# A change to a kernel

A Trainium2 kernel in raw Bass. Each change is traced through the code before it is run; then its result is given, and at the end why.

## The inputs

From the reference program:

~~~python
D_MODEL = 1024
BATCH = 1
SEQ = 256
DEPTH = 1
EPS = 1e-6
ROPE_THETA = 10000.0
Q_BLOCK = 128
A_HEADS = 8
A_HEAD_DIM = 64
A_WIDTH = A_HEADS * A_HEAD_DIM
MOBA_BLOCK = 256
MOBA_TOPK = 3
B_HEADS = 8
B_NOPE = 64
B_ROPE = 32
B_QK = B_NOPE + B_ROPE
B_V = 64
B_Q_RANK = 384
B_KV_RANK = 256
B_WIDTH = B_HEADS * B_V
D_FF = 4 * D_MODEL
IN_SPLITS = (A_WIDTH, A_WIDTH, A_WIDTH, B_Q_RANK, B_KV_RANK, B_ROPE, D_MODEL, D_MODEL)
IN_WIDTH = sum(IN_SPLITS)
kernel_name = "hybrid_gated_moba_mla_block"
_drawn_inputs = setup_inputs
def setup_inputs(seed: int = 0) -> dict:
    key = jax.random.key(seed)
    ks = jax.random.split(key, 15)
    def dense(k, fan_in, shape):
        return jax.random.normal(k, shape, jnp.float32) * fan_in ** -0.5
    def gain(k, shape):
        return 1.0 + 0.02 * jax.random.normal(k, shape, jnp.float32)
    return {
        "x": jax.random.normal(ks[0], (BATCH, SEQ, D_MODEL), jnp.float32),
        "g_mix": gain(ks[1], (DEPTH, D_MODEL)),
        "w_in": dense(ks[2], D_MODEL, (DEPTH, D_MODEL, IN_WIDTH)),
        "b_gate": 0.02 * jax.random.normal(ks[3], (DEPTH, 2, D_MODEL), jnp.float32),
        "g_cq": gain(ks[4], (DEPTH, B_Q_RANK)),
        "w_q_up": dense(ks[5], B_Q_RANK, (DEPTH, B_Q_RANK, B_HEADS * B_QK)),
        "g_ckv": gain(ks[6], (DEPTH, B_KV_RANK)),
        "w_kv_up": dense(ks[7], B_KV_RANK, (DEPTH, B_KV_RANK, B_HEADS * (B_NOPE + B_V))),
        "w_o_a": dense(ks[8], A_WIDTH, (DEPTH, A_WIDTH, D_MODEL)),
        "w_o_b": dense(ks[9], B_WIDTH, (DEPTH, B_WIDTH, D_MODEL)),
        "w_out": dense(ks[10], D_MODEL, (DEPTH, D_MODEL, D_MODEL)),
        "g_mlp": gain(ks[11], (DEPTH, D_MODEL)),
        "w_ff1": dense(ks[12], D_MODEL, (DEPTH, D_MODEL, D_FF)),
        "w_ff2": dense(ks[13], D_FF, (DEPTH, D_FF, D_MODEL)),
        "g_final": gain(ks[14], (D_MODEL,)),
    }
def setup_inputs(seed=0):
    import zlib
    import numpy as np
    out = dict(_drawn_inputs(seed))
    spreads = {}
    factors = {'g_mix': 8.0, 'b_gate': 8.0, 'g_cq': 8.0, 'g_ckv': 8.0, 'g_mlp': 9.054, 'g_final': 8.278}
    for name, (base, spread) in spreads.items():
        noise = np.random.default_rng([zlib.crc32(name.encode()), seed]).standard_normal(out[name].shape)
        drawn = base * np.exp(spread * noise) if base else spread * noise
        out[name] = jnp.asarray(drawn.astype(out[name].dtype))
    for name, factor in factors.items():
        out[name] = (out[name] * factor).astype(out[name].dtype)
    return out
~~~

## The kernel

This version passes the check below. Parts that the changes do not touch are left out, as marked.

~~~python
from contextlib import ExitStack
import numpy as np
import concourse.bass as bass
from concourse import mybir
F32 = mybir.dt.float32
F32R = mybir.dt.float32r
BF16 = mybir.dt.bfloat16
ALU = mybir.AluOpType
ACT = mybir.ActivationFunctionType
AX_X = mybir.AxisListType.X
P = 128
SEQ, D = 256, 1024
TT = SEQ // P
KT = D // P
A_HEADS, A_DIM = 8, 64
A_WIDTH = A_HEADS * A_DIM
B_HEADS, B_NOPE, B_ROPE, B_V = 8, 64, 32, 64
B_QK = B_NOPE + B_ROPE
Q_RANK, KV_RANK = 384, 256
# ... lines 20 to 26 left out
QUART = 256
HALF = 512
COL_QA, COL_KA, COL_VA = 0, A_WIDTH, 2 * A_WIDTH
COL_CQ = 3 * A_WIDTH
# ... lines 31 to 52 stand in the diff
UNITS = U_FF + 4 * FF_CHUNKS
AHEAD = SLOTS - 1
GROUPS = [(path, t, range(h + odd, h + (8 >> t), 2)) for path in range(2) for t in range(TT)
          for h in range(0, 8, 8 >> t) for odd in range(2)]
NG = len(GROUPS)
PAIRS = NG // 2
SCORE_SLOT = (3, 8, 12, 16, 21, 25)
TURN_SLOT = (7, 11, 15, 20, 24, 28)
VALUE_SLOT = (8, 12, 16, 21, 25, 29)
S_BANK = 4
O_GROUP = [max(g for g in range(NG) if GROUPS[g][:2] == (path, t)) for path in range(2) for t in range(TT)]
# ... lines 64 to 69 stand in the diff
REWARM = 4
X_PARTS = ((0, 0, KT), (1, 0, 4), (1, 4, KT))
G_BANK = 1
GLAT_BANK = 7
TURNED = tuple((t, k) for t in range(TT) for k in range(4))
X_BANK = {(0, 0): 4, (0, 1): 5, (0, 2): 2, (0, 3): 3, (1, 0): 4, (1, 1): 5, (1, 2): 3, (1, 3): 3}
X_COL = {(1, 3): P}
BOTH_BANK = {4: 6, 5: 7, 6: 2, 7: 2}
BOTH_READY = {4: 1, 5: 2, 6: 4, 7: 4}
ROW_BANK = (2, 3, 0, 1)
U_BANK = 4
# ... lines 81 to 94 left out
def hybrid_block(nc, x, g_mix, w_in, b_gate, g_cq, w_q_up, g_ckv, w_kv_up, w_o_a, w_o_b, w_out,
# ... lines 96 to 99 left out
    w_q_v = w_q_up[0].rearrange("(k p) n -> p k n", p=P)
    w_kv_v = w_kv_up[0].rearrange("(k p) n -> p k n", p=P)
# ... lines 102 to 104 left out
    with ExitStack() as ctx:
        def sb(name, shape, dt):
            return ctx.enter_context(nc.sbuf_tensor(name, shape, dt))
        def sem(name):
            return ctx.enter_context(nc.semaphore(name))
        raw = sb("raw", [P, SLOTS, SLOT_W], F32)
        whi = sb("whi", [P, SLOTS, SLOT_W], F32R)
        wlo = sb("wlo", [P, SLOTS, SLOT_W], F32R)
        xs = sb("xs", [P, TT, D], F32)
        xT_hi = sb("xT_hi", [P, KT, SEQ], F32R)
        xT_lo = sb("xT_lo", [P, KT, SEQ], F32R)
        lat_hi = sb("lat_hi", [P, 8, SEQ], F32R)
        lat_lo = sb("lat_lo", [P, 8, SEQ], F32R)
# ... lines 118 to 124 stand in the diff
        ident = sb("ident", [P, P], F32)
        ident_h = sb("ident_h", [P, P], BF16)
        causal = sb("causal", [P, P], BF16)
        warm = sb("warm", [P, P], BF16)
        grow = sb("grow", [KT, P], F32)
# ... lines 130 to 134 left out
        rstd = sb("rstd", [P, RSTD_COLS], F32)
# ... lines 136 to 138 left out
        with ExitStack() as mixer:
            gates = mixer.enter_context(nc.sbuf_tensor("gates", [P, TT, 2 * D], F32))
            v_a = mixer.enter_context(nc.sbuf_tensor("v_a", [P, TT, A_WIDTH], F32))
            v_b = mixer.enter_context(nc.sbuf_tensor("v_b", [P, TT, B_HEADS * B_V], F32))
            qkT_a = mixer.enter_context(nc.sbuf_tensor("qkT_a", [P, 2, 4, SEQ], F32))
# ... lines 144 to 147 left out
        ps = ctx.enter_context(nc.psum_tensor("ps", [P, 8, HALF], F32))
        N_MIX, N_CQ, N_CKV, N_MLP, N_FIN = 0, 2, 4, 6, 8
        R_QA, R_QB = 10, 12
        SSQ_MLP, SSQ_FIN = 6, 10
        cq_rows = gates[:, 1, 0:TT * Q_RANK].rearrange("p (t n) -> p t n", t=TT)
# ... lines 153 to 158 stand in the diff
        t24_hi, t24_lo = ([t[:, p, HALF:3 * HALF] for p in range(2)] for t in (t_hi, t_lo))
        left_hi_of = [lat_hi[:, 4 - 4 * p:8 - 4 * p, :].rearrange("p a b -> p (a b)") for p in range(2)]
        left_lo_of = [lat_lo[:, 4 - 4 * p:8 - 4 * p, :].rearrange("p a b -> p (a b)") for p in range(2)]
        left_raw = [rows[:, 2 * p:2 * p + 2, :].rearrange("p a b -> p (a b)") for p in range(2)]
# ... lines 163 to 179 left out
        raw_landed = [sem(f"raw_landed{s}") for s in range(SLOTS)]
# ... lines 181 to 183 left out
        whi_ready = sem("whi_ready")
        wlo_ready = sem("wlo_ready")
# ... lines 186 to 190 left out
        chunk_done = sem("chunk_done")
        act_read = sem("act_read")
        ssq_done = sem("ssq_done")
# ... lines 194 to 205 stand in the diff
        qk_turned = sem("qk_turned")
        qkT_ready = sem("qkT_ready")
        scored = sem("scored")
# ... lines 209 to 264 left out
        fin_rstd = sem("fin_rstd")
        gfin_ready = sem("gfin_ready")
        fin_part = sem("fin_part")
# ... lines 268 to 277 stand in the diff
                first, n, _ = UNITS_OF[c]
                if first <= u < first + n:
# ... lines 280 to 285 stand in the diff
                return mix_done, 3 + (u - U_OUT) // 2
            return (u_done, 2) if u < U_FF + 2 else (w2_used, u - U_FF - 1)
        def bcast(ap, n):
            return ap.unsqueeze(1).broadcast_to([P, n, ap.shape[-1]])
        def unit_source(u):
            for c in range(CHUNKS):
# ... lines 292 to 304 stand in the diff
            n, k = divmod(u - U_OUT, 2)
            return w_out_v[:, 4 * k:4 * k + 4, n * HALF:(n + 1) * HALF]
        def unit_width(u):
            if u >= U_FF:
# ... lines 309 to 314 stand in the diff
            def load_unit(u):
                s, src = u % SLOTS, unit_source(u)
                dst = raw[:, s, 0:unit_width(u)].rearrange("p (k n) -> p k n", k=src.shape[1])
                if u >= SLOTS:
                    sp.wait_ge(wlo_ready, 2 * (u - SLOTS) + 2)
                sp.dma_start(dst, src).then_inc(raw_landed[s], 16)
            def load_first(u, k0, k1, landed):
                src = unit_source(u)
                dst = raw[:, u, 0:unit_width(u)].rearrange("p (k n) -> p k n", k=src.shape[1])
                sp.dma_start(dst[:, k0:k1, :], src[:, k0:k1, :]).then_inc(landed, 16)
            def load_x(i):
                t, cols = X_PARTS[i][0], slice(X_PARTS[i][1] * P, X_PARTS[i][2] * P)
                sp.dma_start(xs[:, t, cols], x_v[:, t, cols]).then_inc(x_landed[i], 16)
            def ff_slot(j):
                return raw[:, (U_FF + j) % SLOTS, :]
            def load_w1(c, p):
                if c == 1:
                    sp.wait_ge(wlo_ready, 2 * (U_FF + p) + 2)
                else:
                    sp.wait_ge(w1_lo, 2 * (2 * (c - 2) + p) + 2)
                cols = c * HALF + p * 256
# ... lines 336 to 380 left out
            for n in range(2):
                cols = slice(HALF + n * QUART, HALF + (n + 1) * QUART)
# ... lines 383 to 387 left out
        def _(pool):
# ... lines 389 to 402 left out
            pool.dma_start(tab_b[:, :, :, :], rope_b).then_inc(tab_landed, 16)
            n_var = [0]
            n_rstd = [0]
            def inverse_root(src, dst, w, width, rest=EPS):
# ... lines 407 to 410 left out
                pool.tensor_tensor(rstd[:, dst:dst + w], var[:, dst:dst + w], neg_half[:, 0:w],
                                   ALU.pow).then_inc(rstd_done, 1)
                n_rstd[0] += 1
                pool.wait_ge(rstd_done, n_rstd[0])
            def scaled(src, dst, factor):
# ... lines 416 to 429 stand in the diff
                pool.dma_start(gates[:, t, :], b_row.partition_broadcast(P)).then_inc(bias_landed, 16)
            pool.wait_ge(scored, NG // 2)
            pool.dma_start(g_mlp_row, g_mlp[0].partition_broadcast(P)).then_inc(grow_landed, 16)
            pool.dma_start(g_fin_row, g_final.partition_broadcast(P)).then_inc(grow_landed, 16)
            def sum_blocks(c, p):
                s = (U_FF + 2 + p) % SLOTS
                rows_of = w_ff2[0, c * HALF + p * 256:c * HALF + (p + 1) * 256, :].rearrange("(f p) n -> p f n", p=P)
                pool.wait_ge(raw_landed[s], 16 * ((U_FF + 2 + p) // SLOTS + 1 + c))
# ... lines 438 to 442 left out
            for t in range(TT):
                first = ssq[:, SSQ_MLP + 2 * t:SSQ_MLP + 2 * t + 1]
                pool.wait_ge(ssq_done, 6 + 2 * t + 1)
                pool.tensor_scalar(var[:, 10:11], first, 1.0 / D, EPS, ALU.mult, ALU.add).then_inc(var_done, 1)
# ... lines 447 to 460 left out
            pool.tensor_tensor(final_rows[:, 1, 0:HALF], xs[:, 1, 0:HALF], g_fin_row[:, 0:HALF],
                               ALU.mult).then_inc(fin_scaled, 1)
# ... lines 463 to 469 left out
        RSTD_MIX, RSTD_QA, RSTD_CQ, RSTD_QB, RSTD_CKV, RSTD_MLP, RSTD_FIN = 1, 2, 3, 4, 5, 6, 8
        @block.scalar
        def _(act):
            def copy(dst, src, scale=1.0):
                return nc.scalar.activation(dst, src, ACT.Copy, scale=scale)
            def high(u, h):
                s, w = u % SLOTS, unit_width(u) // 2
                if h == 0:
# ... lines 478 to 483 stand in the diff
                high(u, 1)
            def squares(src, n, col, junk):
                nc.scalar.activation(junk, src, ACT.Square, accum_out=ssq[:, col:col + 1]).then_inc(ssq_done, 1)
            def chunk(c, t):
                act.wait_ge(chunk_done, TT * c + t + 1)
# ... lines 489 to 529 stand in the diff
            act.wait_ge(gains_turned, 1)
            copy(gcol[:, 0:KT], ps[:, G_BANK, 0:KT]).then_inc(gcol_ready, 1)
            act.wait_ge(gcol_ready, 1)
            def x_high(t, k):
                act.wait_ge(x_turned, TURNED.index((t, 3 if t and k == 2 else k)) + 1)
                col = X_COL.get((t, k), 0)
# ... lines 536 to 541 left out
            def first_high(k):
                w = slice(k * Q_RANK, (k + 1) * Q_RANK)
                act.wait_ge((k_landed + [raw_landed[0]])[k], 16)
                copy(whi[:, 0, w], raw[:, 0, w]).then_inc(k_high[1] if k == 1 else whi_ready, 1)
# ... lines 546 to 577 left out
            for t in range(TT):
                copy(ckv_rows[:, t, :], chunk(CKV, t)[:, 0:KV_RANK],
                     rstd[:, N_MIX + t:N_MIX + t + 1]).then_inc(lat_rows, 1)
            act.wait_ge(lat_rows, 4)
# ... lines 582 to 585 left out
            copy(gcol[:, KT:KT + 5], ps[:, GLAT_BANK, 0:5]).then_inc(gcol_ready, 1)
            act.wait_ge(gcol_ready, 2)
            for k in range(5):
                if k % 2 == 0:
                    act.wait_ge(latT, k // 2 + 1)
                copy(lat_hi[:, k, :], ps[:, 4 + k // 2, (k % 2) * SEQ:(k % 2 + 1) * SEQ],
                     gcol[:, KT + k:KT + k + 1]).then_inc(latT_hi, 1)
            high_unit(8)
            high_unit(9)
            high_unit(10)
# ... lines 596 to 605 stand in the diff
            qkT_copy(3)
# ... lines 607 to 622 stand in the diff
                act.wait_ge(max_ready, g + 1)
                if g >= 2:
                    act.wait_ge(p_turned, g - 1)
                for i, h in enumerate(heads):
                    cols = slice(i * keys, (i + 1) * keys)
# ... lines 628 to 637 left out
            def oT_high(j):
                path, t = divmod(j, 2)
                act.wait_ge(pv_done, O_GROUP[j] + 1)
                copy(oT_hi[:, path, :, t * P:(t + 1) * P],
                     ps[:, O_BANK, :].rearrange("p (b s) -> p b s", b=4)).then_inc(oT_hi_done, 1)
            def pT_copy(g):
                act.wait_ge(p_turned, g + 1)
# ... lines 645 to 657 stand in the diff
                exps(2 * pair)
                exps(2 * pair + 1)
                high(U_GATE + AHEAD + 1 + pair, 0)
# ... lines 661 to 669 left out
            def turned_high(j, done, ready, t, half, scale=1.0):
                act.wait_ge(done, j + 1)
# ... lines 672 to 787 left out
            def final_act(t, n):
# ... lines 789 to 793 left out
                cols = slice(n * HALF, (n + 1) * HALF)
# ... lines 795 to 813 left out
        @block.vector
        def _(dve):
# ... lines 816 to 821 stand in the diff
            def low_unit(u):
                low(u, 0)
                low(u, 1)
            def chunk(c, t):
# ... lines 826 to 832 stand in the diff
                shape = dict(h=heads)
                a = tmp_a.rearrange("p (h n) -> p h n", **shape)
                b = tmp_b.rearrange("p (h n) -> p h n", **shape)
                cos, sin = bcast(tab[:, 0, t, :], heads), bcast(tab[:, 1, t, :], heads)
                nc.vector.scalar_tensor_tensor(out=a, in0=src, scalar=r, in1=cos, op0=ALU.mult, op1=ALU.mult)
                nc.vector.scalar_tensor_tensor(out=b[:, :, 0:half], in0=src[:, :, half:dim], scalar=r,
                                               in1=sin[:, :, 0:half], op0=ALU.mult, op1=ALU.mult)
                nc.vector.scalar_tensor_tensor(out=b[:, :, half:dim], in0=src[:, :, 0:half], scalar=r,
                                               in1=sin[:, :, half:dim], op0=ALU.mult,
# ... lines 842 to 847 stand in the diff
                    src = chunk(c, t).rearrange("p (h n) -> p h n", h=A_HEADS)
                    col = (N_MIX if c == KA else R_QA) + t
                    slot = 2 * (c - KA) + t
# ... lines 851 to 864 stand in the diff
                nc.vector.scalar_tensor_tensor(out=xT_lo[:, k, rows_of], in0=src, scalar=gcol[:, k:k + 1],
                                               in1=xT_hi[:, k, rows_of].bitcast(F32),
                                               op0=ALU.mult, op1=ALU.subtract).then_inc(xT_lo_done, 1)
            def x_low(t, k):
                col = X_COL.get((t, k), 0)
# ... lines 870 to 874 left out
            def first_low(k):
                w = slice(k * Q_RANK, (k + 1) * Q_RANK)
                dve.wait_ge(*(k_high[k], 1) if k < 2 else (whi_ready, k - 1))
                nc.vector.tensor_tensor(wlo[:, 0, w], raw[:, 0, w], whi[:, 0, w].bitcast(F32),
                                        ALU.subtract).then_inc(k_low if k < 2 else wlo_ready, 1)
            dve.wait_ge(k_landed[0], 16)
            nc.vector.tensor_copy(whi[:, 0, 0:Q_RANK], raw[:, 0, 0:Q_RANK]).then_inc(k_high[0], 1)
# ... lines 882 to 889 left out
            for k in range(4, KT):
                x_low_both(k)
                w = slice((k - 4) * Q_RANK, (k - 3) * Q_RANK)
                dve.wait_ge(*(even_high, k // 2 - 1) if k % 2 == 0 else (whi_ready, k // 2 + 1))
                nc.vector.tensor_tensor(wlo[:, 1, w], raw[:, 1, w], whi[:, 1, w].bitcast(F32),
                                        ALU.subtract).then_inc(even_low if k % 2 == 0 else wlo_ready, 1)
            for u in range(2, 7):
                low_unit(u)
            dve.wait_ge(tab_landed, 32)
            dve.wait_ge(rstd_done, RSTD_MIX)
# ... lines 900 to 907 stand in the diff
                dve.wait_ge(latT_hi, min(k // 2 * 2 + 2, 5))
                nc.vector.scalar_tensor_tensor(out=lat_lo[:, k, :],
                                               in0=ps[:, 4 + k // 2, (k % 2) * SEQ:(k % 2 + 1) * SEQ],
                                               scalar=gcol[:, KT + k:KT + k + 1],
                                               in1=lat_hi[:, k, :].bitcast(F32),
                                               op0=ALU.mult, op1=ALU.subtract).then_inc(latT_lo, 1)
            low_unit(8)
            rotate_a(KA)
            low_unit(9)
            low_unit(10)
            dve.wait_ge(rstd_done, RSTD_QA)
            rotate_a(QA)
# ... lines 920 to 931 stand in the diff
                keys, n = P * (t + 1), len(heads)
                src = ps[:, S_BANK + g % 2, :].rearrange("p (h k) -> p h k", h=n)
                diag = src[:, :, t * P:keys]
                dve.wait_ge(scored, g // 2 + 1)
                nc.vector.tensor_tensor(diag, diag, bcast(causal[:, :], n), ALU.add).then_inc(masked, 1)
                dve.wait_ge(masked, g + 1)
                nc.vector.tensor_reduce(negmax[:, g, 0:n], src, AX_X, ALU.max, negate=True).then_inc(max_ready, 1)
            def p_scale(g):
                path, t, heads = GROUPS[g]
                keys, n = P * (t + 1), len(heads)
# ... lines 942 to 944 left out
                nc.vector.reciprocal(r, rowsum[:, 2 * path + t, of]).then_inc(rrow_ready, 1)
                dve.wait_ge(rrow_ready, g + 1)
                p = prob[:, g % 2, :].rearrange("p (h k) -> p h k", h=n)
                nc.vector.tensor_tensor(p, p, r.unsqueeze(2).broadcast_to([P, n, keys]),
                                        ALU.mult).then_inc(p_scaled, 1)
            def oT_low(j):
                path, t = divmod(j, 2)
# ... lines 952 to 1021 left out
            def h_norm(t):
# ... lines 1023 to 1026 left out
                for n in range(2):
                    cols = slice(n * HALF, (n + 1) * HALF)
# ... lines 1029 to 1196 left out
            def gain(n):
                cols = slice(n * HALF, (n + 1) * HALF)
# ... lines 1199 to 1221 left out
            for n in range(2):
                cols = slice(HALF + n * QUART, HALF + (n + 1) * QUART)
# ... lines 1224 to 1227 left out
        def _(pe):
            def product(dst, a_hi, a_lo, b_hi, b_lo, start, stop):
                nc.tensor.matmul(dst, a_hi, b_hi, start=start, stop=False)
                nc.tensor.matmul(dst, a_hi, b_lo, start=False, stop=False)
                return nc.tensor.matmul(dst, a_lo, b_hi, start=False, stop=stop)
            def turn(bank, srcs, width, done):
                for b, src in enumerate(srcs):
                    m = nc.tensor.transpose(ps[0:width, bank, b * P:(b + 1) * P], src, ident[:, :])
                m.then_inc(done, 1)
            def blocks(ap, w=P):
                return [ap[:, b * w:(b + 1) * w] for b in range(4)]
            def proj(c, k, row_blocks=range(TT)):
# ... lines 1240 to 1242 left out
                if u == 0:
                    pe.wait_ge(k_low if k < 2 else wlo_ready, k % 2 + 1)
                elif u == 1:
                    pe.wait_ge(*(even_low, k // 2 - 1) if k % 2 == 0 else (wlo_ready, k // 2 + 1))
                elif k % kts == 0:
                    pe.wait_ge(wlo_ready, 2 * u + (1 if kts % 2 == 0 else 2))
                elif kts % 2 == 0 and k % kts == kts // 2:
                    pe.wait_ge(wlo_ready, 2 * u + 2)
                if k == 0 and c - 2 in ACT_READ:
# ... lines 1252 to 1262 stand in the diff
                    if k == kn - 1:
                        m.then_inc(chunk_done, 1)
                if k % kts == kts - 1 and k < kn - 1 and TT - 1 in row_blocks:
                    m.then_inc(chunk_half, 1)
            def proj_all(c, start=0, end=None):
# ... lines 1268 to 1289 stand in the diff
                turn(5, [tiles[k][:, t, :] for k in (2, 3) for t in range(TT)], P, latT)
                turn(6, [tiles[k][:, t, :] for k in (4,) for t in range(TT)], P, latT)
            pe.wait_ge(warm_ready, 1)
            def keep_busy(n, bank=0):
                for _ in range(n):
                    nc.tensor.matmul(ps[:, bank, 0:P], warm[:, :], warm[:, :], start=True, stop=True)
            keep_busy(WARM_UP[0])
            def turn_x(t, k):
                if k < 4:
                    bank, col = X_BANK[t, k], X_COL.get((t, k), 0)
                else:
                    bank, col = BOTH_BANK[k], k % 2 * SEQ + t * P
# ... lines 1302 to 1317 left out
            def highs(k):
                dst, a_hi, _, b_hi, _ = first_part(k)
# ... lines 1320 to 1322 left out
            def x_lows(k):
                dst, _, a_lo, b_hi, _ = first_part(k)
                pe.wait_ge(xT_lo_done, TURNED.index((0, k)) + 1)
                nc.tensor.matmul(dst, a_lo, b_hi, start=False, stop=False)
            def w_lows(k):
                dst, a_hi, _, _, b_lo = first_part(k)
# ... lines 1329 to 1362 left out
            nc.tensor.transpose(ps[:, GLAT_BANK, 0:5], grow_lat[:, :], ident[0:5, 0:5]).then_inc(gains_turned, 1)
            turn_latents()
            proj_all(KA, 6)
            proj_all(QA, 0, 6)
            pe.wait_ge(latT_lo, 2)
            turn_qk(0)
            turn_qk(1)
# ... lines 1370 to 1376 stand in the diff
            pe.wait_ge(latT_lo, 5)
# ... lines 1378 to 1414 stand in the diff
            def values(pair):
                path, t, _ = GROUPS[2 * pair]
# ... lines 1417 to 1424 stand in the diff
                for i in range(len(GROUPS[2 * pair][2])):
                    for kb in range(t + 1):
                        for g in (2 * pair, 2 * pair + 1):
                            h, b = GROUPS[g][2][i], i * (t + 1) + kb
                            m = nc.tensor.matmul(ps[h % 2 * 64:h % 2 * 64 + 64, O_BANK, h // 2 * P:(h // 2 + 1) * P],
                                                 v[:, kb, h * 64:(h + 1) * 64],
                                                 prob[:, 2 + g % 2, b * P:(b + 1) * P],
# ... lines 1432 to 1440 stand in the diff
                    values(VALUE_SLOT.index(slot))
                if slot in TURN_SLOT:
                    g = 2 * TURN_SLOT.index(slot)
# ... lines 1444 to 1446 left out
            def mixer_out(i):
                t, n = divmod(i, 2)
                for path in range(2):
                    u = U_WO + 2 * n + path
                    if t == 0:
                        pe.wait_ge(wlo_ready, 2 * u + 2)
                    if path == 0:
                        if i == 0:
                            pe.wait_ge(oT_lo_done, 4)
                            pe.wait_ge(gate_lin, TT * (NGATE - 1))
                        elif i == 1:
                            pe.wait_ge(gate_lin, TT * NGATE)
# ... lines 1459 to 1522 left out
            def mlp_out_last(t, p, n):
# ... lines 1524 to 1526 left out
                for part in range(1 + halves):
                    for f in range(2):
                        w = slice(f * D + n * HALF, f * D + (n + 1) * HALF)
                        bank, cols = ROW_BANK[2 * t + n], slice(0, HALF)
                        if halves:
                            w = slice(w.start + part * QUART, w.start + (part + 1) * QUART)
                            bank, cols = (bank, U_BANK)[part], slice(0, QUART)
# ... lines 1534 to 1641 left out
~~~

## The check

Each version is built for the chip and then run in the instruction-level simulator with its race detector on. The run must end, and the outputs must be finite and agree with the reference within bounds. A version can fail by a data race, a semaphore race, a deadlock, NaN or inf, wrong values, a read of memory that it has not written, or a refusal by the build. The simulator fills memory that was never written with NaN and refuses most reads of bytes that still belong to an earlier tile.

## Change 1, to the kernel above

~~~diff
--- before.py
+++ after.py
@@ -31,22 +31,18 @@
 COL_CKV = COL_CQ + Q_RANK
 CKV_W = KV_RANK + B_ROPE
 COL_GATE = COL_CKV + CKV_W
-CQ, CKV, KA, QA, VA, QB0, QB1, KVB0, KVB1, GATE0 = range(10)
+CQ, CKV, KA, QA, VA, GATE0 = range(6)
 NGATE = 2 * D // HALF
 CHUNKS = GATE0 + NGATE
-SHAPE = {CQ: (Q_RANK, KT), CKV: (CKV_W, KT), KA: (HALF, KT), QA: (HALF, KT), VA: (HALF, KT),
-         QB0: (4 * B_QK, 3), QB1: (4 * B_QK, 3), KVB0: (HALF, 2), KVB1: (HALF, 2)}
+SHAPE = {CQ: (Q_RANK, KT), CKV: (CKV_W, KT), KA: (HALF, KT), QA: (HALF, KT), VA: (HALF, KT)}
 SHAPE.update({GATE0 + n: (HALF, KT) for n in range(NGATE)})
 SLOTS = 4
 SLOT_W = 2048
-UNITS_OF = {}
-_u = 0
-for _c in range(CHUNKS):
-    _n = 2 if SHAPE[_c][1] == KT else 1
-    UNITS_OF[_c] = (_u, _n, SHAPE[_c][1] // _n)
-    _u += _n
-U_GATE = UNITS_OF[GATE0][0]
-U_WO = _u
+U_QB = 2 * GATE0
+U_KVB = U_QB + 2
+U_GATE = U_KVB + 2
+UNITS_OF = {_c: (2 * _c if _c < GATE0 else U_GATE + 2 * (_c - GATE0), 2, KT // 2) for _c in range(CHUNKS)}
+U_WO = U_GATE + 2 * NGATE
 U_OUT = U_WO + 4
 U_FF = U_OUT + 4
 FF_CHUNKS = D_FF // HALF
@@ -64,6 +60,12 @@
 T_BANK = (6, 4)
 O_BANK = 7
 QK_BANK = (7, 4, 5, 6)
+QN_BANK = (2, 3)
+QR_BANK = (0, 1)
+KN_BANK = (4, 7)
+VB_BANK = (0, 1)
+QR_TURNED = 6
+OWN = 4 * B_NOPE
 Y_BANK = (2, 0, 2, 0)
 RSTD_COLS = 24
 WARM_UP = (22, 7)
@@ -118,7 +120,7 @@
         qkT_b = sb("qkT_b", [P, 2, 8, SEQ], F32)
         rows = sb("rows", [P, 4, HALF], F32)
         prob = sb("prob", [P, 4, HALF], F32)
-        k_rope = sb("k_rope", [P, TT, B_ROPE], F32)
+        k_rope = sb("k_rope", [P, TT, 2 * B_ROPE], F32)
         k_tmp = sb("k_tmp", [P, 2, B_ROPE], F32)
         tab_a = sb("tab_a", [P, 2, TT, A_DIM], F32)
         tab_b = sb("tab_b", [P, 2, TT, B_ROPE], F32)
@@ -153,6 +155,8 @@
         ckv_rows = gates[:, 1, TT * Q_RANK:TT * (Q_RANK + KV_RANK)].rearrange("p (t n) -> p t n", t=TT)
         g_mlp_row = qkT_b[:, 1, 0:4, :].rearrange("p a b -> p (a b)")
         g_fin_row = qkT_b[:, 1, 4:8, :].rearrange("p a b -> p (a b)")
+        qn_T, kn_T = (qkT_b[:, w, 0:4, :] for w in range(2))
+        qr_T, kr_T = qkT_b[0:2 * B_ROPE, 0, 4:8, :], qkT_b[0:2 * B_ROPE, 1, 4, :]
         oT_hi = lat_hi[:, :, :].rearrange("p (path k) s -> p path k s", path=2)
         oT_lo = lat_lo[:, :, :].rearrange("p (path k) s -> p path k s", path=2)
         t3_hi, t3_lo = ([t[:, p, 0:HALF] for p in range(2)] for t in (t_hi, t_lo))
@@ -194,12 +198,21 @@
         var_done = sem("var_done")
         rstd_done = sem("rstd_done")
         lat_rows = sem("lat_rows")
+        lat_normed = sem("lat_normed")
         latT = sem("latT")
         latT_hi = sem("latT_hi")
         latT_lo = sem("latT_lo")
         rope_part = sem("rope_part")
         rows_dve = sem("rows_dve")
-        rows_act = sem("rows_act")
+        qn_done = sem("qn_done")
+        qn_ready = sem("qn_ready")
+        qr_done = sem("qr_done")
+        qr_turned = sem("qr_turned")
+        qr_ready = sem("qr_ready")
+        kn_done = sem("kn_done")
+        kn_ready = sem("kn_ready")
+        vb_done = sem("vb_done")
+        vb_ready = sem("vb_ready")
         krope_done = sem("krope_done")
         krope_turned = sem("krope_turned")
         krope_spread = sem("krope_spread")
@@ -268,10 +281,8 @@
         fin_rows = sem("fin_rows")
         fin_rows_act = sem("fin_rows_act")
         out_stored_act = sem("out_stored_act")
-        ACT_READ = {CQ: (lat_rows, 2), CKV: (lat_rows, 4), VA: (act_read, 2), QB0: (rows_act, 2),
-                    QB1: (rows_act, 4), KVB0: (rows_act, 6), KVB1: (rows_act, 8)}
-        DVE_READ = {CKV: (krope_done, 2), KA: (rows_dve, 2), QA: (rows_dve, 4), QB0: (rows_dve, 6),
-                    QB1: (rows_dve, 8)}
+        ACT_READ = {CQ: (lat_rows, 2), CKV: (lat_rows, 4), QA: (qn_ready, 2), VA: (vb_ready, 2)}
+        DVE_READ = {CKV: (krope_done, 2), KA: (rows_dve, 2)}
         DVE_READ.update({GATE0 + q: (gate_lin, TT * (q + 1)) for q in range(NGATE)})
         def used(u):
             for c in range(CHUNKS):
@@ -280,6 +291,8 @@
                     if u < first + n - 1:
                         return chunk_half, 1 + sum(UNITS_OF[b][1] == 2 for b in range(c))
                     return chunk_done, TT * (c + 1)
+            if u < U_GATE:
+                return (qr_done, TT) if u < U_KVB else (vb_done, TT)
             if u < U_OUT:
                 return y_done, 4 + u - U_WO + 1
             if u < U_FF:
@@ -292,13 +305,13 @@
                 first, n, kts = UNITS_OF[c]
                 if first <= u < first + n:
                     k0, w = (u - first) * kts, SHAPE[c][0]
-                    if c in (QB0, QB1):
-                        return w_q_v[:, :, (c - QB0) * w:(c - QB0 + 1) * w]
-                    if c in (KVB0, KVB1):
-                        return w_kv_v[:, :, (c - KVB0) * w:(c - KVB0 + 1) * w]
                     col = {CQ: COL_CQ, CKV: COL_CKV, KA: COL_KA, QA: COL_QA, VA: COL_VA}.get(
                         c, COL_GATE + (c - GATE0) * HALF)
                     return w_in_v[:, k0:k0 + kts, col:col + w]
+            if u < U_KVB:
+                return w_q_v[:, :, (u - U_QB) * 4 * B_QK:(u - U_QB + 1) * 4 * B_QK]
+            if u < U_GATE:
+                return w_kv_v[:, :, (u - U_KVB) * HALF:(u - U_KVB + 1) * HALF]
             if u < U_OUT:
                 n, path = divmod(u - U_WO, 2)
                 return w_o_v[path][:, :, n * HALF:(n + 1) * HALF]
@@ -309,6 +322,15 @@
                 return SLOT_W
             s = unit_source(u).shape
             return s[1] * s[2]
+        def up_part(u, h):
+            k_tiles, n = (3, B_QK) if u < U_KVB else (2, B_NOPE + B_V)
+            cols = slice(0, B_NOPE) if h == 0 else slice(B_NOPE, n)
+            width = 4 * (cols.stop - cols.start)
+            start = h * k_tiles * OWN
+            src = raw[:, u % SLOTS, 0:k_tiles * 4 * n].rearrange("p (k h n) -> p k h n", k=k_tiles, h=4)[:, :, :, cols]
+            dst = [w[:, u % SLOTS, start:start + k_tiles * width].rearrange("p (k h n) -> p k h n", k=k_tiles, h=4)
+                   for w in (whi, wlo)]
+            return src, dst[0], dst[1]
         block = ctx.enter_context(nc.Block())
         @block.sync
         def _(sp):
@@ -416,14 +438,21 @@
                 pool.tensor_scalar(rstd[:, dst:dst + TT], rstd[:, src:src + TT], factor, None,
                                    ALU.mult).then_inc(rstd_done, 1)
                 n_rstd[0] += 1
+            def normed(rows_of, col):
+                pool.wait_ge(rstd_done, n_rstd[0])
+                for t in range(TT):
+                    pool.tensor_scalar(rows_of[:, t, :], rows_of[:, t, :], rstd[:, col + t:col + t + 1], None,
+                                       ALU.mult).then_inc(lat_normed, 1)
             pool.wait_ge(ssq_done, 2)
             inverse_root(ssq[:, N_MIX:N_MIX + TT], N_MIX, TT, D)
             scaled(N_MIX, R_QA, SCALE_A)
             pool.wait_ge(ssq_done, 4)
             inverse_root(ssq[:, N_CQ:N_CQ + TT], N_CQ, TT, Q_RANK)
             scaled(N_CQ, R_QB, SCALE_B)
+            normed(cq_rows, R_QB)
             pool.wait_ge(ssq_done, 6)
             inverse_root(ssq[:, N_CKV:N_CKV + TT], N_CKV, TT, KV_RANK)
+            normed(ckv_rows, N_CKV)
             pool.wait_ge(latT, 3)
             b_row = b_gate[0].rearrange("a d -> (a d)")
             for t in range(TT):
@@ -478,6 +507,10 @@
                     act.wait_ge(raw_landed[s], 16 * (u // SLOTS + 1))
                     if u >= SLOTS:
                         act.wait_ge(*used(u - SLOTS))
+                if U_QB <= u < U_GATE:
+                    src, hi, _ = up_part(u, h)
+                    copy(hi, src).then_inc(whi_ready, 1)
+                    return
                 copy(whi[:, s, h * w:(h + 1) * w], raw[:, s, h * w:(h + 1) * w]).then_inc(whi_ready, 1)
             def high_unit(u):
                 high(u, 0)
@@ -489,41 +522,26 @@
                 return ps[:, 2 * (c % 2) + t, 0:SHAPE[c][0]]
             def qkT_copy(e):
                 act.wait_ge(qk_turned, e + 1)
-                bank = QK_BANK[e % 4]
-                src = ps[:, bank, :].rearrange("p (b s) -> p b s", b=4)
-                if e < 4:
-                    which, t = 1 - e // 2, e % 2
-                    copy(qkT_a[:, which, :, t * P:(t + 1) * P], src).then_inc(qkT_ready, 1)
-                elif e < 8:
-                    c, t = (e - 4) // 2, e % 2
-                    copy(qkT_b[0:B_QK, 0, 4 * c:4 * c + 4, t * P:(t + 1) * P],
-                         src[0:B_QK, :, :]).then_inc(qkT_ready, 1)
-                else:
-                    c, t = (e - 8) // 2, e % 2
-                    for odd in range(2):
-                        m = copy(qkT_b[0:B_NOPE, 1, 4 * c + odd:4 * c + 4:2, t * P:(t + 1) * P],
-                                 src[odd * B_NOPE:(odd + 1) * B_NOPE, 0:2, :])
-                    m.then_inc(qkT_ready, 1)
-            def up_rows(c, t):
-                src = chunk(c, t).rearrange("p (h n) -> p h n", h=4)
-                slot = 2 * ((c - QB0) % 2) + t
-                dst = rows[:, slot, 0:4 * B_QK].rearrange("p (h n) -> p h n", h=4)[:, :, 0:B_NOPE]
-                if c >= KVB0:
-                    dst = rows[:, slot, 0:4 * B_NOPE].rearrange("p (h n) -> p h n", h=4)
-                    act.wait_ge(qk_turned, 4 + 2 * (c - KVB0) + t + 1)
-                    act.wait_ge(rstd_done, RSTD_CKV)
-                    r = rstd[:, N_CKV + t:N_CKV + t + 1]
-                    h = 4 * (c - KVB0)
-                    copy(v_b[:, t, h * B_V:(h + 4) * B_V].rearrange("p (h n) -> p h n", h=4),
-                         src[:, :, B_NOPE:B_NOPE + B_V], r)
-                else:
-                    act.wait_ge(qk_turned, 2 * (c - QB0) + t + 1)
-                    act.wait_ge(rstd_done, RSTD_QB)
-                    r = rstd[:, R_QB + t:R_QB + t + 1]
-                copy(dst, src[:, :, 0:B_NOPE], r).then_inc(rows_act, 1)
-            def up_both(c):
-                up_rows(c, 0)
-                up_rows(c, 1)
+                which, t = 1 - e // 2, e % 2
+                copy(qkT_a[:, which, :, t * P:(t + 1) * P],
+                     ps[:, QK_BANK[e], :].rearrange("p (b s) -> p b s", b=4)).then_inc(qkT_ready, 1)
+            def q_own(i):
+                act.wait_ge(qn_done, i + 1)
+                copy(qn_T[:, 2 * i:2 * i + 2, :],
+                     ps[:, QN_BANK[i], :].rearrange("p (b s) -> p b s", b=2)).then_inc(qn_ready, 1)
+            def k_own(i):
+                act.wait_ge(kn_done, i + 1)
+                copy(kn_T[:, 2 * i:2 * i + 2, :],
+                     ps[:, KN_BANK[i], :].rearrange("p (b s) -> p b s", b=2)).then_inc(kn_ready, 1)
+            def q_rotated():
+                act.wait_ge(qr_turned, 1)
+                for odd in range(2):
+                    m = copy(qr_T[:, odd:4:2, :], ps[odd * 2 * B_ROPE:(odd + 1) * 2 * B_ROPE, QR_TURNED, :]
+                             .rearrange("p (b s) -> p b s", b=2))
+                m.then_inc(qr_ready, 1)
+            def v_rows(t):
+                act.wait_ge(vb_done, t + 1)
+                copy(v_b[:, t, :], ps[:, VB_BANK[t], :]).then_inc(vb_ready, 1)
             act.dma_start(grow[:, :], g_mix[0].rearrange("(k p) -> k p", p=P)).then_inc(gmix_landed, 16)
             act.wait_ge(zeroed, 4)
             nc.scalar.activation(rrow[:, 0, 0:TT], neg_half[:, :], ACT.Exp)
@@ -596,10 +614,7 @@
             qkT_copy(0)
             qkT_copy(1)
             act.wait_ge(krope_turned, 1)
-            for t in range(TT):
-                copy(qkT_b[B_NOPE:B_QK, 1, :, t * P:(t + 1) * P],
-                     ps[0:B_ROPE, QK_BANK[2], t * P:(t + 1) * P]
-                     .unsqueeze(1).broadcast_to([B_ROPE, B_HEADS, P])).then_inc(krope_spread, 1)
+            copy(kr_T, ps[0:2 * B_ROPE, QK_BANK[2], 0:SEQ]).then_inc(krope_spread, 1)
             high_unit(11)
             high_unit(12)
             qkT_copy(2)
@@ -607,16 +622,13 @@
             for t in range(TT):
                 copy(v_a[:, t, :], chunk(VA, t), rstd[:, N_MIX + t:N_MIX + t + 1]).then_inc(act_read, 1)
             high_unit(13)
-            up_both(QB0)
+            q_own(0)
+            q_own(1)
             high_unit(14)
-            up_both(QB1)
             high_unit(15)
-            qkT_copy(4)
-            qkT_copy(5)
-            up_both(KVB0)
+            k_own(0)
+            k_own(1)
             high_unit(16)
-            qkT_copy(6)
-            qkT_copy(7)
             def exps(g):
                 path, t, heads = GROUPS[g]
                 keys = P * (t + 1)
@@ -645,13 +657,10 @@
                 if g >= 2:
                     act.wait_ge(pv_done, g - 1)
                 copy(prob[:, 2 + g % 2, :], ps[:, T_BANK[g % 2], :]).then_inc(pT_ready, 1)
-            up_both(KVB1)
-            qkT_copy(8)
-            qkT_copy(9)
-            qkT_copy(10)
-            high(U_GATE + AHEAD, 0)
-            qkT_copy(11)
-            high(U_GATE + AHEAD, 1)
+            v_rows(0)
+            v_rows(1)
+            high_unit(U_GATE + AHEAD)
+            q_rotated()
             for pair in range(PAIRS):
                 if 2 * pair - 1 in O_GROUP:
                     oT_high(O_GROUP.index(2 * pair - 1))
@@ -816,6 +825,10 @@
             def low(u, h):
                 s, w = u % SLOTS, unit_width(u) // 2
                 dve.wait_ge(whi_ready, 2 * u + h + 1)
+                if U_QB <= u < U_GATE:
+                    src, hi, lo = up_part(u, h)
+                    nc.vector.tensor_tensor(lo, src, hi.bitcast(F32), ALU.subtract).then_inc(wlo_ready, 1)
+                    return
                 nc.vector.tensor_tensor(wlo[:, s, h * w:(h + 1) * w], raw[:, s, h * w:(h + 1) * w],
                                         whi[:, s, h * w:(h + 1) * w].bitcast(F32),
                                         ALU.subtract).then_inc(wlo_ready, 1)
@@ -826,7 +839,7 @@
                 dve.wait_ge(chunk_done, TT * c + t + 1)
                 return ps[:, 2 * (c % 2) + t, 0:SHAPE[c][0]]
             n_rot = [0]
-            def rotate(src, dst, tab, t, r, heads, dim, tmp_a, tmp_b, done, before):
+            def rotate(src, dst, tab, t, r, heads, dim, tmp_a, tmp_b, done, before, copies=1):
                 if before:
                     dve.wait_ge(done, before)
                 half = dim // 2
@@ -842,6 +855,8 @@
                                                op1=ALU.mult).then_inc(rope_part, 1)
                 n_rot[0] += 1
                 dve.wait_ge(rope_part, n_rot[0])
+                if copies > 1:
+                    a, b = bcast(tmp_a, copies), bcast(tmp_b, copies)
                 nc.vector.tensor_tensor(dst, a, b, ALU.add).then_inc(done, 1)
             def rotate_a(c):
                 for t in range(TT):
@@ -851,14 +866,12 @@
                     rotate(src, rows[:, slot, :].rearrange("p (h n) -> p h n", h=A_HEADS), tab_a, t,
                            rstd[:, col:col + 1], A_HEADS, A_DIM, prob[:, 0, :],
                            prob[:, 1, :], rows_dve, slot)
-            def rotate_qb(c):
-                for t in range(TT):
-                    src = chunk(c, t).rearrange("p (h n) -> p h n", h=4)[:, :, B_NOPE:B_QK]
-                    slot = 2 * (c - QB0) + t
-                    dve.wait_ge(rows_act, slot + 1)
-                    dst = rows[:, slot, 0:4 * B_QK].rearrange("p (h n) -> p h n", h=4)[:, :, B_NOPE:B_QK]
-                    rotate(src, dst, tab_b, t, rstd[:, R_QB + t:R_QB + t + 1], 4, B_ROPE,
-                           prob[:, 0, 0:4 * B_ROPE], prob[:, 1, 0:4 * B_ROPE], rows_dve, 4 + slot)
+            def rotate_q(t):
+                dve.wait_ge(qr_done, t + 1)
+                dve.wait_ge(qk_turned, t + 1)
+                rotate(ps[:, QR_BANK[t], 0:QUART].rearrange("p (h n) -> p h n", h=B_HEADS),
+                       rows[:, t, 0:QUART].rearrange("p (h n) -> p h n", h=B_HEADS), tab_b, t, 1.0, B_HEADS, B_ROPE,
+                       prob[:, 0, 0:QUART], prob[:, 1, 0:QUART], rows_dve, 2 * TT + t)
             nc.vector.memset(warm[:, :], 0.0).then_inc(warm_ready, 1)
             def split_low(k, rows_of, src, hi_done):
                 dve.wait_ge(xT_hi_done, hi_done)
@@ -900,8 +913,8 @@
             for t in range(TT):
                 dve.wait_ge(lat_rows, 3 + t)
                 rotate(chunk(CKV, t)[:, KV_RANK:CKV_W].rearrange("p (h n) -> p h n", h=1),
-                       k_rope[:, t:t + 1, :], tab_b, t, rstd[:, N_MIX + t:N_MIX + t + 1], 1, B_ROPE,
-                       k_tmp[:, 0, :], k_tmp[:, 1, :], krope_done, t)
+                       k_rope[:, t, :].rearrange("p (c n) -> p c n", c=2), tab_b, t,
+                       rstd[:, N_MIX + t:N_MIX + t + 1], 1, B_ROPE, k_tmp[:, 0, :], k_tmp[:, 1, :], krope_done, t, 2)
             low_unit(7)
             dve.wait_ge(gcol_ready, 2)
             for k in range(5):
@@ -920,12 +933,10 @@
             low_unit(11)
             low_unit(12)
             low_unit(13)
-            dve.wait_ge(rstd_done, RSTD_QB)
-            rotate_qb(QB0)
+            rotate_q(0)
+            rotate_q(1)
             low_unit(14)
-            rotate_qb(QB1)
             low_unit(15)
-            dve.wait_ge(krope_done, 2)
             low_unit(16)
             def row_max(g):
                 path, t, heads = GROUPS[g]
@@ -1252,11 +1263,9 @@
                     pe.wait_ge(*ACT_READ[c - 2])
                 if k == 0 and c - 2 in DVE_READ:
                     pe.wait_ge(*DVE_READ[c - 2])
-                up = QB0 <= c <= KVB1
-                a_hi, a_lo, k0 = (lat_hi, lat_lo, 0 if c < KVB0 else 3) if up else (xT_hi, xT_lo, 0)
                 for t in row_blocks:
                     m = product(ps[:, 2 * (c % 2) + t, 0:w],
-                                a_hi[:, k0 + k, t * P:(t + 1) * P], a_lo[:, k0 + k, t * P:(t + 1) * P],
+                                xT_hi[:, k, t * P:(t + 1) * P], xT_lo[:, k, t * P:(t + 1) * P],
                                 whi[:, u % SLOTS, k % kts * w:(k % kts + 1) * w],
                                 wlo[:, u % SLOTS, k % kts * w:(k % kts + 1) * w],
                                 k == 0, k == kn - 1)
@@ -1268,22 +1277,45 @@
                 for k in range(start, SHAPE[c][1] if end is None else end):
                     proj(c, k)
             def turn_qk(e):
-                slot = e % 4
                 if e == 2:
-                    pe.wait_ge(krope_spread, TT)
-                if e < 8:
-                    pe.wait_ge(rows_dve, e + 1)
-                if e >= 4:
-                    pe.wait_ge(rows_act, e - 4 + 1)
-                    pe.wait_ge(qkT_ready, e - 3)
-                if e >= 8:
-                    turn(QK_BANK[e % 4], blocks(rows[:, slot, :])[0:2], P, qk_turned)
-                elif e >= 4:
-                    turn(QK_BANK[e % 4], blocks(rows[:, slot, 0:4 * B_QK], B_QK), B_QK, qk_turned)
-                else:
-                    turn(QK_BANK[e % 4], blocks(rows[:, slot, :]), P, qk_turned)
+                    pe.wait_ge(krope_spread, 1)
+                pe.wait_ge(rows_dve, e + 1)
+                turn(QK_BANK[e], blocks(rows[:, e, :]), P, qk_turned)
+            def own_parts(u, k_tiles, k0, bank, done):
+                pe.wait_ge(wlo_ready, 2 * u + 1)
+                for b in range(2):
+                    for k in range(k_tiles):
+                        w = slice(k * OWN + b * P, k * OWN + (b + 1) * P)
+                        m = product(ps[:, bank, b * SEQ:(b + 1) * SEQ], whi[:, u % SLOTS, w], wlo[:, u % SLOTS, w],
+                                    lat_hi[:, k0 + k, :], lat_lo[:, k0 + k, :], k == 0, k == k_tiles - 1)
+                m.then_inc(done, 1)
+            def last_parts(u, k_tiles, n, k0, banks, done):
+                pe.wait_ge(wlo_ready, 2 * u + 4)
+                s = u % SLOTS
+                for t in range(TT):
+                    for k in range(k_tiles):
+                        a = (slice(None), k0 + k, slice(t * P, (t + 1) * P))
+                        w = slice(k_tiles * OWN + k * n, k_tiles * OWN + (k + 1) * n)
+                        m = product(ps[:, banks[t], 0:2 * n].rearrange("p (u n) -> p u n", u=2), lat_hi[a], lat_lo[a],
+                                    whi[:, s:s + 2, w], wlo[:, s:s + 2, w], k == 0, k == k_tiles - 1)
+                    m.then_inc(done, 1)
+            def up_queries():
+                pe.wait_ge(rows_dve, 2 * TT)
+                for i in range(2):
+                    own_parts(U_QB + i, 3, 0, QN_BANK[i], qn_done)
+                pe.wait_ge(act_read, TT)
+                last_parts(U_QB, 3, 4 * B_ROPE, 0, QR_BANK, qr_done)
+            def up_keys():
+                pe.wait_ge(qkT_ready, 2)
+                for i in range(2):
+                    own_parts(U_KVB + i, 2, 3, KN_BANK[i], kn_done)
+                pe.wait_ge(rows_dve, 3 * TT)
+                last_parts(U_KVB, 2, 4 * B_V, 3, VB_BANK, vb_done)
+            def turn_rotated():
+                pe.wait_ge(qkT_ready, 4)
+                turn(QR_TURNED, [rows[:, t, b * P:(b + 1) * P] for b in range(2) for t in range(TT)], P, qr_turned)
             def turn_latents():
-                pe.wait_ge(lat_rows, 4)
+                pe.wait_ge(lat_normed, 4)
                 tiles = [cq_rows[:, :, k * P:(k + 1) * P] for k in range(3)] + \
                         [ckv_rows[:, :, k * P:(k + 1) * P] for k in range(2)]
                 turn(4, [tiles[k][:, t, :] for k in (0, 1) for t in range(TT)], P, latT)
@@ -1370,7 +1402,8 @@
             pe.wait_ge(latT_lo, 4)
             pe.wait_ge(krope_done, 2)
             for t in range(TT):
-                m = nc.tensor.transpose(ps[0:B_ROPE, QK_BANK[2], t * P:(t + 1) * P], k_rope[:, t, :], ident[:, :])
+                m = nc.tensor.transpose(ps[0:2 * B_ROPE, QK_BANK[2], t * P:(t + 1) * P],
+                                        k_rope[:, t, :], ident[:, :])
             m.then_inc(krope_turned, 1)
             proj_all(QA, 6)
             proj_all(VA, 0, 6)
@@ -1378,37 +1411,38 @@
             turn_qk(2)
             turn_qk(3)
             proj_all(VA, 6)
-            proj_all(QB0)
-            proj_all(QB1)
-            turn_qk(4)
-            turn_qk(5)
-            proj_all(KVB0)
-            turn_qk(6)
-            turn_qk(7)
-            proj_all(KVB1)
+            up_queries()
+            up_keys()
             def scores(pair):
                 path, t, _ = GROUPS[2 * pair]
                 keys = P * (t + 1)
                 heads = [h for both in zip(GROUPS[2 * pair][2], GROUPS[2 * pair + 1][2]) for h in both]
                 if pair == 0:
-                    pe.wait_ge(qkT_ready, 11)
+                    pe.wait_ge(qkT_ready, 4)
+                    pe.wait_ge(kn_ready, 1)
                 else:
                     pe.wait_ge(pT_ready, 2 * pair)
                 if pair == NG // 4:
-                    pe.wait_ge(qkT_ready, 12)
-                for i, h in enumerate(heads):
-                    dst = ps[:, S_BANK + i % 2, i // 2 * keys:(i // 2 + 1) * keys]
-                    if path == 0:
-                        b = h % 2 * A_DIM
-                        q, k = (qkT_a[b:b + A_DIM, w, h // 2, :] for w in range(2))
-                    else:
-                        q, k = (qkT_b[0:B_QK, w, h, :] for w in range(2))
-                    m = nc.tensor.matmul(dst, q[:, t * P:(t + 1) * P], k[:, 0:keys], start=True, stop=True)
+                    pe.wait_ge(qn_ready, 2)
+                    pe.wait_ge(kn_ready, 2)
+                    pe.wait_ge(qr_ready, 1)
+                for i in range(0, len(heads), 2):
+                    cols, rows_of = slice(i // 2 * keys, (i // 2 + 1) * keys), slice(t * P, (t + 1) * P)
+                    for h in heads[i:i + 2]:
+                        b = slice(h % 2 * A_DIM, h % 2 * A_DIM + A_DIM)
+                        q, k = (qkT_a[b, w, h // 2, :] for w in range(2)) if path == 0 else \
+                            (w[b, h // 2, :] for w in (qn_T, kn_T))
+                        m = nc.tensor.matmul(ps[:, S_BANK + h % 2, cols], q[:, rows_of], k[:, 0:keys], start=True,
+                                             stop=(path == 0))
+                    for h in heads[i:i + 2] if path == 1 else ():
+                        b = slice(h % 2 * B_ROPE, (h % 2 + 1) * B_ROPE)
+                        m = nc.tensor.matmul(ps[:, S_BANK + h % 2, cols], qr_T[b, h // 2, rows_of], kr_T[b, 0:keys],
+                                             start=False, stop=True)
                 m.then_inc(scored, 1)
             def turn_p(g):
                 pe.wait_ge(p_scaled, g + 1)
                 if g == 0:
-                    pe.wait_ge(qkT_ready, 12)
+                    pe.wait_ge(qr_ready, 1)
                 elif g % 2 == 0:
                     pe.wait_ge(pT_ready, g - 1)
                 turn(T_BANK[g % 2], blocks(prob[:, g % 2, :]), P, p_turned)
@@ -1417,8 +1451,9 @@
                 pe.wait_ge(pT_ready, 2 * pair + 2)
                 if pair == 0:
                     pe.wait_ge(act_read, 2)
+                    pe.wait_ge(kn_ready, 2)
                 if pair == PAIRS // 2:
-                    pe.wait_ge(rows_act, 8)
+                    pe.wait_ge(vb_ready, 2)
                 if 2 * pair - 1 in O_GROUP:
                     pe.wait_ge(oT_lo_done, O_GROUP.index(2 * pair - 1) + 1)
                 v = (v_a, v_b)[path]
@@ -1432,9 +1467,8 @@
                                                  start=(kb == 0), stop=(kb == t))
                 m.then_inc(pv_done, 2)
             for slot in range(NGATE * KT):
-                if slot in (1, 2):
-                    turn_qk(6 + 2 * slot)
-                    turn_qk(7 + 2 * slot)
+                if slot == SCORE_SLOT[0]:
+                    turn_rotated()
                 if slot in SCORE_SLOT:
                     scores(SCORE_SLOT.index(slot))
                 if slot in VALUE_SLOT:
~~~

### Trace

**1. Hunks in order.**
- Constants: QB/KVB chunks go. GATE0=5; U_QB=10, U_KVB=12, U_GATE=14, U_WO=22. New bank tuples, OWN=256.
- `k_rope` becomes [P,2,64]. `qn_T`, `kn_T`, `qr_T`, `kr_T` are views of `qkT_b`.
- Ten semaphores are added and `rows_act` is removed.
- `ACT_READ`, `DVE_READ`, `used`, `unit_source` and the new `up_part` change.
- Pool: `normed` scales `cq_rows` and `ckv_rows` in place, with `lat_normed`.
- ACT: `q_own`, `k_own`, `q_rotated`, `v_rows`, and one `kr_T` copy.
- DVE: `up_part` lows, `copies=2` for the rope key, `rotate_q`.
- PE: `own_parts`, `last_parts`, `turn_rotated`, two-part scores, new waits.

**2. Unit numbers and counters.** Old numbering: ten units for CQ..VA, then four single-unit chunks 10..13, gates at 14. The new numbering gives the same values. Every remaining chunk has two units, so `chunk_half` target 1+c matches one increment per chunk; gate 0 (c=5) gets 6. `chunk_done` TT*(c+1)=12 for gate 0 follows five chunks of two. Bank parity: gate 0 was c=9 and is c=5, both banks 2,3.

**3. Weight repack.** u=10: slot 2, raw holds 3*4*96=1152. h=0 takes columns 0:64 into 0..768; h=1 takes 64:96 with start 768, ending at 1152. u=12: 2*4*128=1024, halves at 0 and 512. The low half waits `whi_ready` 2u+h+1 and writes the same region of `wlo`. Each unit still adds two to each counter, so the SP reload wait `2*(u-SLOTS)+2` holds. After merging, each operand has at most three free dims.

**4. Slot reuse.** u=14 overwrites slot 2 after `used(10)` = (qr_done,2). `qr_done` comes from `last_parts`, issued after both `own_parts`; the Trainium skill's TensorE page states matmuls complete in program order, so this covers them. u=16 and 17 wait `vb_done` 2 likewise.

**5. Latent normalisation.** Could the pool scale rows still being squared? `normed(cq_rows, R_QB)` follows `ssq_done` 4 and `rstd_done` 4; `normed(ckv_rows, N_CKV)` follows `ssq_done` 6 and 5. The square calls themselves are left out; `act.wait_ge(lat_rows, 4)` stands before the last ones. `turn_latents` waits `lat_normed` 4 = 2+2. The bias DMA into `gates` waits `latT` 3, behind those transposes. `normed` adds nothing to `rstd_done`, so the RSTD constants stay valid. The scale is linear, so moving it ahead of the up projection preserves the values, and the later factors are gone (`scalar` 1.0, `copy` without scale).

**6. Own parts.** u=10: wait wlo 21, lhsT = `whi` k*256+b*128, two heads of 64; rhs is 256 tokens. Output column b*256, head pair 2i+b, matching `qn_T[:, 2*i:2*i+2, :]`. Group b=1 clears the bank's bits only after group b=0 is complete. Banks 2,3 held QA, read by DVE: `rows_dve` 4 closes that. Banks 7,4 were read by `qkT_copy(0)` and `(1)`: `qkT_ready` 2.

**7. Last parts.** u=10: s=2, slots 2:4; u=12: slots 0:2. Waits 24 and 28 cover both units. Output is 2*128=256 or 2*256=512 columns, one bank. Order (unit, head, n) is head order, as `rotate_q` and `v_b` expect. Banks 0,1: VA read closed by `act_read` 2; QR read by DVE closed by `rows_dve` 6 before VB. Gate 1 waits `vb_ready` 2; gate 0 waits `qn_ready` 2.

**8. Rotations.** `rotate_q(t)` overwrites rows slot t after `qk_turned` t+1 and waits `rows_dve` 4+t, protecting the `prob` scratch. For the key, `bcast(tmp_a, 2)` is [P,2,32], matching the split `k_rope`. It transposes to 64 partitions in bank 5, freed by `latT_lo` 4; `krope_spread` 1 precedes turn 2 into that bank.

**9. Rotated queries.** Blocks (b,t) land at columns b*256+t*128. Partition is (h%4)*32+n. Partitions odd*64.. go to index 2b+odd = h//2, partition (h%2)*32+n, exactly what `scores` reads. Bank 6 is free by `qkT_ready` 4; `rows_dve` 6 was met in `up_keys`. `turn_p(0)` into bank 6 waits `qr_ready`.

**10. Deadlock?** ACT: high 13, q_own, high 14 (qr_done), high 15, k_own, high 16 (vb_done), v_rows, high 17, q_rotated. DVE: low 11..13, rotate_q, low 14.. . PE QN needs wlo 21/23, QR 24, KN 25/27, VB 28 and rows_dve 6. Low 13 needs high 13, which needs chunk_done 10, already passed. Rotation waits only on QR. Gate 0 slots 0..2 use unit 14, available before `q_rotated`; slot 3 issues the turn. No cycle appears.

**11. Scores.** Pair 0 needs banks 4,5: `kn_ready` 1 and `qkT_ready` 4. Pair 3 waits qn, kn, qr; `kr_T` came through `krope_spread`. For each two heads: own products with start=True in banks 4 and 5, then rope products start=False in the same columns. The next start comes after that group closed, so no sum is lost. Could different row tiles meet in one bank? Heads of one product kind use different banks. Odd-head own rows 64..127 and rope rows 32..63 share bank 5 in different tile sizes; the Trainium skill's PSUM page measures collision between row tiles of one tiling mode and gives no measurement across modes. Program order does order their writes.

**12. Values and aliases.** Pair 0 into bank 7 waits `kn_ready` 2; pair 3 waits `vb_ready` 2. The MLP gain DMA over `qkT_b[:,1]` waits `scored` 6, all six pairs, the sixth incremented on the rope matmul. oT overwrites `lat_hi` after `pv_done`, behind `vb_done` on PE.

**13. Space.** Printed tensors with the 512-byte `k_rope`: 98304+8192+16384+16384+16384+8192+8192+512+256+1024+512+512+768+512+96 = 176224; mixer 32768 makes 208992. Usable about 212,800 leaves about 3,800 for omitted small tensors; growth is 256. Their total cannot be formed. Nine net semaphores against the 256 on the core, of which some are reserved, is likewise not countable.

**14. Weighing.** No printed line gives a fault. The riskiest new access is VB written over the QR banks while DVE may read them, closed by `pe.wait_ge(rows_dve, 3 * TT)`; next is the mixed-row-tile accumulation in bank 5. The forecast is a pass, with residual doubt on omitted lines.

Verdict before the run: it passes the check (chance of passing: 80 in 100).

### Result

The version passed the check. It also gave the right result on a Trainium2 chip.

## Why change 1 passed

A near version failed with a data race:

~~~text
PsumBankConflict: PSUM bank conflict (core 0): PE WRITE(ps) and the earlier PE WRITE(ps) both use PSUM bank 4, partitions 0-31, and nothing orders them: the earlier instruction is PE instruction #568 and engine PE is only synchronized with PE instructions through #559. PSUM collision: two Tensor Engine matmuls from different row tiles (stationary operands at SBUF partitions 0 and 64, tiling mode 32x128) write the same PSUM bank quadrant (partitions 0-127 and 0-127) without ordering. The PE array runs different row tiles of one tiling mode concurrently; on trn2 this is NRT error 1004 (PSUM_COLLISION) at 4 or more fp32 columns per matmul and silently wrong sums at 1-2 columns.
[cut]
~~~

From that version to this one (the hunks that bear on the fault; 4 others are left out):

~~~diff
--- before.py
+++ after.py
@@ -156,5 +156,6 @@
         g_mlp_row = qkT_b[:, 1, 0:4, :].rearrange("p a b -> p (a b)")
         g_fin_row = qkT_b[:, 1, 4:8, :].rearrange("p a b -> p (a b)")
-        qn_T, qr_T, kr_T, kn_T = qkT_b[:, 0, 0:4, :], qkT_b[:, 0, 4:6, :], qkT_b[:, 0, 6, :], qkT_b[:, 1, 0:4, :]
+        qn_T, kn_T = (qkT_b[:, w, 0:4, :] for w in range(2))
+        qr_T, kr_T = qkT_b[0:2 * B_ROPE, 0, 4:8, :], qkT_b[0:2 * B_ROPE, 1, 4, :]
         oT_hi = lat_hi[:, :, :].rearrange("p (path k) s -> p path k s", path=2)
         oT_lo = lat_lo[:, :, :].rearrange("p (path k) s -> p path k s", path=2)
@@ -535,5 +536,8 @@
             def q_rotated():
                 act.wait_ge(qr_turned, 1)
-                copy(qr_T, ps[:, QR_TURNED, :].rearrange("p (b s) -> p b s", b=2)).then_inc(qr_ready, 1)
+                for odd in range(2):
+                    m = copy(qr_T[:, odd:4:2, :], ps[odd * 2 * B_ROPE:(odd + 1) * 2 * B_ROPE, QR_TURNED, :]
+                             .rearrange("p (b s) -> p b s", b=2))
+                m.then_inc(qr_ready, 1)
             def v_rows(t):
                 act.wait_ge(vb_done, t + 1)
@@ -1432,6 +1436,6 @@
                                              stop=(path == 0))
                     for h in heads[i:i + 2] if path == 1 else ():
-                        b = slice(h % 4 * B_ROPE, (h % 4 + 1) * B_ROPE)
-                        m = nc.tensor.matmul(ps[:, S_BANK + h % 2, cols], qr_T[b, h // 4, rows_of], kr_T[b, 0:keys],
+                        b = slice(h % 2 * B_ROPE, (h % 2 + 1) * B_ROPE)
+                        m = nc.tensor.matmul(ps[:, S_BANK + h % 2, cols], qr_T[b, h // 2, rows_of], kr_T[b, 0:keys],
                                              start=False, stop=True)
                 m.then_inc(scored, 1)
~~~

In `scores`, heads of equal parity share a bank through `S_BANK + h % 2`: bank 4 holds all even heads. The easiest break is two rope products from different row tiles writing that bank.

In the near version, `b = slice(h % 4 * B_ROPE, (h % 4 + 1) * B_ROPE)` put head 0 at partition 0 and head 2 at partition 64, both in bank 4. The message names those partitions, mode 32x128 and bank 4. Any two neighbouring even heads differ this way (0 and 2, 2 and 4, 4 and 6), and so do the odd heads in bank 5; the message names no heads. Both writes stand on the PE queue in program order, yet the checker accepts no order from that. The rule is in the message and on the PSUM page: different row tiles may not access one bank at once.

Here `b = slice(h % 2 * B_ROPE, (h % 2 + 1) * B_ROPE)` ties the row tile to the parity that picks the bank: rope rows 0 to 31 for bank 4, rows 32 to 63 for bank 5. The own products follow the same rule at 0 and 64. The split copy in `q_rotated`, two moves of 64 partitions into `qr_T[:, odd:4:2, :]`, supplies that layout, indexed by `h // 2`.

Bank 5 still sees own rows from 64 and rope rows from 32. The message speaks of one tiling mode, and these differ. The simulator accepted them; the chip run gave the right result.

The trace in hindsight. The forecast was right. Step 11 decided it but closed the row-tile risk loosely. Its "Heads of one product kind use different banks" is false: heads 0 and 2 both use bank 4; `h % 2` in the rope slice keeps them on one row tile. Its "Program order does order their writes" was said of two tiling modes, and nothing shown contradicts it there; it would be false as a protection between row tiles of one mode, where the near message rejects two PE writes issued in order. Step 10 has "Rotation waits only on QR"; `rotate_q` also waits on `qk_turned`, and `rotate` on `rows_dve` and `rope_part`.

Step 14 ranked the guarded VB reuse above the row-tile choice. Steps 5 and 13 rested partly on left-out lines: the square calls and the small tensors. The result settles the space and semaphore doubts and shows this mixed-mode use of bank 5 working in the chip run.

To carry over. When a change splits K into row slices of the PE array, tabulate bank, start partition and tiling mode per matmul over all loop trips, and check that two row tiles of one tiling mode never write the same bank and quadrant without a wait or an explicit drain between them.
